# A change to a kernel

A Trainium2 kernel in raw Bass. Each change is traced through the code before it is run; then its result is given, and at the end why.

## The inputs

From the reference program:

~~~python
D_MODEL = 1024
BATCH = 1
SEQ = 1024
DEPTH = 2
GRID_W = 64
D_ATTN = D_MODEL // 2
D_HGRN = D_MODEL // 4
D_CONV = D_MODEL - D_ATTN - D_HGRN
HEAD_DIM = 64
N_HEADS = D_ATTN // HEAD_DIM
N_KV_HEADS = 2
KV_GROUP = N_HEADS // N_KV_HEADS
ROPE_THETA = 10000.0
Q_BLOCK = 128
HGRN_HEAD_DIM = 64
HGRN_HEADS = D_HGRN // HGRN_HEAD_DIM
HGRN_CHUNK = 64
F_MIN = 1e-6
CONV_WIDTH = 31
CONV_PAD = (CONV_WIDTH - 1) // 2
D_FF = ((8 * D_MODEL // 3 + 255) // 256) * 256
EPS = 1e-6
LN_EPS = 1e-5
SPLITS = (D_ATTN, N_KV_HEADS * HEAD_DIM, N_KV_HEADS * HEAD_DIM,
          D_HGRN, D_HGRN, D_HGRN, D_HGRN, D_HGRN, D_CONV, D_CONV)
D_IN_PROJ = int(sum(SPLITS))
SPLIT_IDX = tuple(int(c) for c in np.cumsum(SPLITS)[:-1])
kernel_name = "hybrid_attn_hgrn2_conformer_encoder"
_drawn_inputs = setup_inputs
def setup_inputs(seed: int = 0) -> dict:
    key = jax.random.key(seed)
    ks = jax.random.split(key, 24)
    f32 = jnp.float32
    def gain(k, shape):
        return 1.0 + 0.02 * jax.random.normal(k, shape, f32)
    def bias(k, shape):
        return 0.02 * jax.random.normal(k, shape, f32)
    def dense(k, shape, fan_in):
        return jax.random.normal(k, shape, f32) * fan_in ** -0.5
    return {
        "x": jax.random.normal(ks[0], (BATCH, SEQ, D_MODEL), f32),
        "mix_norm_w": gain(ks[1], (DEPTH, D_MODEL)),
        "w_in": dense(ks[2], (DEPTH, D_MODEL, D_IN_PROJ), D_MODEL),
        "q_norm_w": gain(ks[3], (DEPTH, HEAD_DIM)),
        "k_norm_w": gain(ks[4], (DEPTH, HEAD_DIM)),
        "hgrn_lb_logits": 0.5 * jax.random.normal(ks[5], (DEPTH, 2, D_HGRN), f32),
        "hgrn_gnorm_w": gain(ks[6], (DEPTH, HGRN_HEAD_DIM)),
        "conv_dw_w": dense(ks[7], (DEPTH, CONV_WIDTH, D_CONV), CONV_WIDTH),
        "conv_dw_b": bias(ks[8], (DEPTH, D_CONV)),
        "conv_ln_w": gain(ks[9], (DEPTH, D_CONV)),
        "conv_ln_b": bias(ks[10], (DEPTH, D_CONV)),
        "conv_pw_w": dense(ks[11], (DEPTH, D_CONV, D_CONV), D_CONV),
        "conv_pw_b": bias(ks[12], (DEPTH, D_CONV)),
        "attn_out_norm_w": gain(ks[13], (DEPTH, D_ATTN)),
        "conv_out_norm_w": gain(ks[14], (DEPTH, D_CONV)),
        "w_out": dense(ks[15], (DEPTH, D_MODEL, D_MODEL), D_MODEL),
        "ffn_norm_w": gain(ks[16], (DEPTH, D_MODEL)),
        "w_gate": dense(ks[17], (DEPTH, D_MODEL, D_FF), D_MODEL),
        "w_up": dense(ks[18], (DEPTH, D_MODEL, D_FF), D_MODEL),
        "w_down": dense(ks[19], (DEPTH, D_FF, D_MODEL), D_FF),
    }
def setup_inputs(seed=0):
    import zlib
    import numpy as np
    out = dict(_drawn_inputs(seed))
    spreads = {}
    factors = {'q_norm_w': 4.278,
     'k_norm_w': 4.7,
     'hgrn_gnorm_w': 8.0,
     'conv_ln_w': 4.287,
     'conv_ln_b': 4.122,
     'attn_out_norm_w': 3.235,
     'conv_out_norm_w': 5.447,
     'ffn_norm_w': 3.748,
     'conv_pw_b': 4.9}
    for name, (base, spread) in spreads.items():
        noise = np.random.default_rng([zlib.crc32(name.encode()), seed]).standard_normal(out[name].shape)
        drawn = base * np.exp(spread * noise) if base else spread * noise
        out[name] = __import__('jax').numpy.asarray(drawn.astype(out[name].dtype))
    for name, factor in factors.items():
        out[name] = (out[name] * factor).astype(out[name].dtype)
    return out
~~~

## The kernel

This version passes the check below. Parts that the changes do not touch are left out, as marked.

~~~python
from contextlib import ExitStack
import numpy as np
import concourse.bass as bass
from concourse import mybir
ALU = mybir.AluOpType
ACT = mybir.ActivationFunctionType
AX = mybir.AxisListType
F32 = mybir.dt.float32
F32R = mybir.dt.float32r
U8 = mybir.dt.uint8
U32 = mybir.dt.uint32
BF16 = mybir.dt.bfloat16
P = 128
DEPTH = 2
S = 1024
D = 1024
KT = D // P
HALF = 512
HD = 64
D_ATTN, D_HGRN, D_CONV = 512, 256, 256
N_KV = 2
GRID_W = 64
ROPE_THETA = 10000.0
CONV_WIDTH = 31
PAD = CONV_WIDTH // 2
D_FF = 2816
FT = D_FF // P
# ... lines 28 to 35 stand in the diff
            6, 7, 12, 13,
            14, 15)
GROUPS = (8, 8, 6)
N_IN, N_OUT = len(IN_ORDER), D // P
JOBS = N_IN + N_OUT + sum(2 * g + N_OUT for g in GROUPS)
JOB_OUT = N_IN
JOB_FFN = JOB_OUT + N_OUT
# ... lines 43 to 51 left out
def build(nc, x_in, w8, w6, vecs, lb_in, pw_in, consts, cos_sin_in, masks_in, y):
    with ExitStack() as ctx:
        base = [16512]
        def at(name, offset, shape, dt=F32):
            return nc.alloc_sbuf_tensor_at(name, shape, dt, offset=offset)
        def sb(name, shape, dt=F32, size=4):
            off = base[0]
            n = size
            for d in shape[1:]:
                n *= d
            base[0] += (n + 31) // 32 * 32
            return at(name, off, shape, dt)
        def sem(name):
            return ctx.enter_context(nc.semaphore(name))
        X0 = base[0]
        X = sb("x_res", [P, KT, S])
        H0 = base[0]
        HH = sb("h_hi", [P, KT, S], F32R)
        HL = sb("h_lo", [P, KT, S], F32R)
        WR = sb("w_raw", [P, 2, KT, P])
        WH = sb("w_hi", [P, 2, KT, P], F32R)
        WL = sb("w_lo", [P, 2, KT, P], F32R)
        cst = sb("consts", [P, NCONST])
        vec_all = sb("vec_all", [P, DEPTH, NVEC])
# ... lines 76 to 82 stand in the diff
        lb = sb("lb", [P, 8])
        small = sb("small", [P, 16])
        negmax = sb("negmax", [P, 64])
# ... lines 86 to 92 stand in the diff
        AL = at("act_lo", A0 + 32768, [P, 8, S], F32R)
        T0 = at("tmp0", A0 + 65792, [P, S])
        T1 = at("tmp1", A0 + 65792 + 4096, [P, S])
        cos_sin = at("cos_sin", A0 + 65792, [P, 2, S])
        cos, sin = cos_sin[:, 0, :], cos_sin[:, 1, :]
# ... lines 98 to 104 stand in the diff
        SN = at("gate_k", A0 + 8448 + 16384, [P, 4, S])
        QV = at("hgrn_qv", A0 + 8448 + 32768, [P, 4, S])
        G = at("hgrn_g", A0 + 8448 + 49152, [P, 2, S])
        QKV = at("qkv", X0, [P, 6, S])
        CA = at("conv_acc", X0 + 24576, [P, 2, S])
        RQ = at("rope_rs", A0 + 8448, [P, S])
# ... lines 111 to 130 stand in the diff
        KLL = at("k_lo", off, [P, N_KV, S], F32R); off += 8192
        QS = at("q_stack", off, [P, 2, HALF], F32R); off += 4096
        assert off <= H0 + 65536 - 8192
        off = A0 + 8448
        VST = at("v_stack", off, [P, KT, N_KV, 2, HD], F32R); off += 8192
        PTH = at("pt_hi", off, [P, 2, HALF], F32R); off += 4096
        PTL = at("pt_lo", off, [P, 2, HALF], F32R); off += 4096
        OT = at("o_tmp", off, [HD, HALF]); off += 2048
# ... lines 139 to 142 left out
        B01 = ctx.enter_context(nc.psum_tensor("b01", [P, 2, HALF], F32))
        B23 = ctx.enter_context(nc.psum_tensor("b23", [P, 2, HALF], F32))
        B45 = ctx.enter_context(nc.psum_tensor("b45", [P, 2, HALF], F32))
        B67 = ctx.enter_context(nc.psum_tensor("b67", [P, 2, HALF], F32))
        JP = (B01, B23)
        def flat(t):
            return t[:, :, :].rearrange("p a b -> p (a b)")
# ... lines 150 to 170 left out
        s_rsq = sem("rope_square")
        s_rst = sem("rope_stat")
        s_rrt = sem("rope_root")
        s_rn = sem("rope_normed")
        s_rr = sem("rope_rotated")
        s_rd = sem("rope_done")
        s_dw = sem("dw_step")
# ... lines 178 to 197 stand in the diff
        s_kq = sem("k_split_hi")
        s_kl2 = sem("k_split_lo")
        s_kd = sem("k_dup")
        s_vt = sem("v_transposed")
        s_vh = sem("v_hi")
        s_vl = sem("v_lo")
        s_qh = sem("q_hi")
        s_ql2 = sem("q_lo")
        s_as = sem("attn_scores")
        s_mx = sem("attn_max")
        s_ex = sem("attn_exp")
        s_ri = sem("attn_rinv")
        s_pn = sem("attn_p_pool")
        s_pm = sem("attn_p_dve")
        s_pt = sem("attn_pt")
        s_pth = sem("attn_pt_hi")
        s_ptl = sem("attn_pt_lo")
        s_pv = sem("attn_pv")
        s_ot = sem("attn_o_lo")
        s_oo = sem("attn_o_done")
        def wait_alone(eng, s, value):
# ... lines 219 to 231 stand in the diff
            sp.dma_start(X[:, :, :], x_in).then_inc(s_x, 16)
            for dst, src in ((cst[:], consts), (vec_all[:], vecs), (lbl[:], lb_in), (pw_all[:], pw_in),
                             (mask_f32[:], masks_in)):
                sp.dma_start(dst, src).then_inc(s_const, 16)
            for s in counters:
                sp.sem_inc(s, 1)
# ... lines 238 to 240 left out
            def stream(l, jobs, first_job, first_block, src):
                kt = src.shape[2] // P
                view = src.rearrange("j p (k c) -> j p k c", k=kt)
                with sp.Fori(0, jobs // 2) as j:
                    for slot in range(2):
                        blk = first_block + 2 * j + slot
# ... lines 247 to 261 left out
        def _(pool):
            pool.memset(small[:, 8:9], 0.0).then_inc(s_split, 1)
            pool.memset(small[:, 9:10], 0.0).then_inc(s_split, 1)
            def split(slot, job):
                ge(pool, s_whi, job + 1)
                pool.tensor_tensor(WL[:, slot, :, :], WR[:, slot, :, :], WH[:, slot, :, :].bitcast(F32),
                                   ALU.subtract).then_inc(s_split, 1)
            split(0, 0)
            def splits(l, first_job, jobs):
                with pool.Fori(0, jobs // 2) as j:
                    split(1, l * JOBS + first_job + 2 * j + 1)
                    split(0, l * JOBS + first_job + 2 * j + 2)
            with pool.Fori(0, DEPTH) as l:
# ... lines 275 to 293 stand in the diff
                    pool.tensor_scalar(PB[:, u % 2, 0, :], PB[:, u % 2, 0, :], rinv[:, n:n + 1], None,
                                       ALU.mult).then_inc(s_pn, 1)
                splits(l, JOB_OUT, N_OUT)
                first = JOB_FFN
                pairs = 0
                for gi, g in enumerate(GROUPS):
                    with pool.Fori(0, g) as j:
# ... lines 301 to 304 left out
                        pool.tensor_tensor(AL[:, bass.ds(j, 1), :].rearrange("p o s -> p (o s)"), T1[:, :],
                                           AH[:, bass.ds(j, 1), :].rearrange("p o s -> p (o s)").bitcast(F32),
                                           ALU.subtract).then_inc(s_al, 1)
# ... lines 308 to 311 left out
        def _(act):
            def round_hi(slot, job, count, done):
                act.wait_ge(s_raw[slot], count)
                ge(act, s_job, done)
                act.copy(WH[:, slot, :, :], WR[:, slot, :, :]).then_inc(s_whi, 1)
            round_hi(0, 0, 16, 0)
            def next_hi(par, pair, job):
                ge(act, s_job, job)
                if par == 0:
                    act.wait_ge(s_raw[1], (pair + 1) * 16)
                    act.copy(WH[:, 1, :, :], WR[:, 1, :, :]).then_inc(s_whi, 1)
                else:
                    act.wait_ge(s_raw[0], (pair + 2) * 16)
                    act.copy(WH[:, 0, :, :], WR[:, 0, :, :]).then_inc(s_whi, 1)
# ... lines 326 to 332 left out
            def norm_hi(l, n):
                ge(act, s_stat, l * 2 + n + 1)
                act.activation(RS[:, :], flat(B45), ACT.Sqrt, bias=small[:, 1:2], scale=1.0 / D).then_inc(s_root, 1)
# ... lines 336 to 357 left out
            act.activation(lbl[:, :, :], lbl[:, :, :], ACT.Exp).then_inc(s_lbe, 1)
            with act.Fori(0, DEPTH) as l:
                norm_hi(l, 0)
                act.dma_start(cos_sin[:, :, :], cos_sin_in).then_inc(s_rope, 16)
                def to_qkv(j, par, ps):
                    act.copy(QKV[:, bass.ds(2 * j + par, 1), :].rearrange("p o s -> p (o s)"), ps).then_inc(s_free[par], 1)
# ... lines 364 to 370 left out
                for t in range(5):
                    ge(act, s_rst, l * 5 + t)
                    act.activation(RQ2[:, :], QKV[:, t, :], ACT.Square).then_inc(s_rsq, 1)
                    ge(act, s_rst, l * 5 + t + 1)
                    ge(act, s_rn, l * 5 + t)
                    act.activation(RQ[:, :], flat(B45), ACT.Sqrt, bias=small[:, 2:3] if t < 4 else small[:, 1:2],
                                   scale=1.0 if t < 4 else 1.0 / HD).then_inc(s_rrt, 1)
                def gates(j, par, ps):
                    i = bass.ds(2 * j + par, 1)
                    act.activation(SF[:, i, :].rearrange("p o s -> p (o s)"), ps, ACT.Sigmoid)
                    act.activation(SN[:, i, :].rearrange("p o s -> p (o s)"), ps, ACT.Sigmoid,
                                   scale=-1.0).then_inc(s_free[par], 1)
                ge(act, s_rd, l * 5 + 5)
                job_pairs(l, 10, 4, gates, gates)
                def to_qv(j, par, ps):
                    act.copy(QV[:, bass.ds(2 * j + par, 1), :].rearrange("p o s -> p (o s)"), ps).then_inc(s_free[par], 1)
                job_pairs(l, 14, 4, to_qv, to_qv)
                def to_g(j, par, ps):
                    act.activation(G[:, par, :], ps, ACT.Silu).then_inc(s_free[par], 1)
                job_pairs(l, 18, 2, to_g, to_g)
# ... lines 391 to 420 stand in the diff
                    act.activation(NR[:, t, :], flat(ps), ACT.Sqrt, bias=small[:, 1:2],
                                   scale=1.0 / HD).then_inc(s_ta, 1)
                ge(act, s_tv, tv + 2)
                act.activation(SQT[:, 0:2, :], CA[:, :, :], ACT.Square).then_inc(s_ta, 1)
                ge(act, s_tp, tp + 4)
                act.activation(NR[:, 0, :], flat(B23), ACT.Sqrt, bias=small[:, 3:4],
                               scale=1.0 / D_CONV).then_inc(s_ta, 1)
# ... lines 428 to 431 left out
                ins.then_inc(s_ta, 1)
# ... lines 433 to 437 left out
                ins.then_inc(s_ta, 1)
                ge(act, s_tp, tp + 6)
                act.activation(NR[:, 0, :], flat(B01), ACT.Sqrt, bias=small[:, 1:2],
                               scale=1.0 / D_CONV).then_inc(s_ta, 1)
                act.drain()
                for g in range(N_KV):
                    act.copy(KHH[64 * g:64 * g + 64, g, :], QKV[64 * g:64 * g + 64, 4, :]).then_inc(s_kq, 1)
                act.drain()
                for g in range(N_KV):
                    o = 64 - 64 * g
                    act.copy(KHH[o:o + 64, g, :], KHH[64 * g:64 * g + 64, g, :].bitcast(F32)).then_inc(s_kd, 1)
                ge(act, s_kl2, l * 2 + 2)
                for g in range(N_KV):
                    o = 64 - 64 * g
                    act.copy(KLL[o:o + 64, g, :], KLL[64 * g:64 * g + 64, g, :].bitcast(F32)).then_inc(s_kd, 1)
                ge(act, s_vt, l + 1)
                act.copy(VST[:, :, :, 0, :], B67[:, :, :].rearrange("p a (b g e) -> p (a b) g e", g=N_KV, e=HD)).then_inc(s_vh, 1)
                def q_hi(u):
# ... lines 456 to 459 left out
                    act.copy(QS[r, u % 2, :], QKV[r, t, h * HALF:(h + 1) * HALF]).then_inc(s_qh, 1)
# ... lines 461 to 492 left out
                for n, (k, src) in enumerate(MIX):
                    if n == 4:
                        ge(act, s_tp, tp + 7)
                        act.activation(NR[:, 0, :], flat(B45), ACT.Sqrt, bias=small[:, 1:2],
                                       scale=1.0 / D_ATTN).then_inc(s_ta, 1)
# ... lines 498 to 501 left out
                    act.copy(HH[:, k, :], src).then_inc(s_mh, 1)
# ... lines 503 to 505 left out
                first, pairs = JOB_FFN, 0
                for gi, g in enumerate(GROUPS):
                    with act.Fori(0, g) as j:
# ... lines 509 to 513 left out
                        act.activation(T0[:, :], flat(B01), ACT.Silu).then_inc(s_free[0], 1)
# ... lines 515 to 517 left out
                        act.copy(AH[:, bass.ds(j, 1), :].rearrange("p o s -> p (o s)"), T1[:, :]).then_inc(s_ah, 1)
# ... lines 519 to 528 left out
        def _(dve):
            SUB, MUL, ADD = ALU.subtract, ALU.mult, ALU.add
            def mul(out, a, b):
                return dve.tensor_tensor(out, a, b, MUL)
            dve.memset(small[:, 1:2], EPS)
            dve.memset(small[:, 2:3], EPS * HD)
# ... lines 535 to 542 stand in the diff
                dve.drain()
                ge(dve, s_sq, i + 1)
                dve.tensor_tensor(ACC[:, :], ACC[:, :], SQ[:, :], ADD).then_inc(s_acc, 1)
            dve.wait_ge(s_x, 16)
            for k in range(KT):
                add_square(k)
# ... lines 549 to 558 left out
            dve.tensor_copy(small[:, 8:9], ll[:, 0, 0:1]).then_inc(s_small, 1)
# ... lines 560 to 605 left out
            with dve.Fori(0, DEPTH) as l:
# ... lines 607 to 618 left out
                def glu(j, par, ps):
                    ge(dve, s_free[0], l * (JOBS // 2) + 3 + j + 1)
                    u = U[:, bass.ds(j, 1), PAD:PAD + S].rearrange("p o s -> p (o s)")
                    dve.tensor_tensor(u, ps, u, MUL).then_inc(s_free[1], 1)
                job_pairs(l, 6, 4, None, glu)
                dve.wait_ge(s_rope, (l + 1) * 16)
                for t in range(5):
# ... lines 626 to 629 left out
                    dve.scalar_tensor_tensor(src, src, col("qn" if t < 4 else "kn"), RQ[:, :], MUL, MUL).then_inc(s_rn, 1)
# ... lines 631 to 634 left out
                    dve.tensor_tensor(src, src, RT[:, :], ADD).then_inc(s_rd, 1)
                dve.drain()
                for w in range(CONV_WIDTH):
                    for t in range(2):
# ... lines 639 to 645 left out
                        ins.then_inc(s_dw, 1)
                dve.drain()
                for par in range(2):
                    ge(dve, s_free[par], l * (JOBS // 2) + 7)
                for dt in range(4):
                    dve.tensor_scalar(SF[:, dt, :], SF[:, dt, :], lb[:, 4 + dt:5 + dt], lb[:, dt:dt + 1], MUL, ADD)
                    dve.tensor_scalar(SN[:, dt, :], SN[:, dt, :], lb[:, 4 + dt:5 + dt], None, MUL)
# ... lines 653 to 660 stand in the diff
                for dt in range(4):
                    run = SF[:, dt, :] if dt < 2 else SF[:, dt, ::-1]
# ... lines 663 to 729 stand in the diff
                dve.reciprocal(NR[:, :, :], NR[:, :, :])
                dve.drain()
                dve.scalar_tensor_tensor(HO[:, :, :], HO[:, :, :], col("hgn"), NR[:, :, :], MUL, MUL)
                dve.drain()
                mul(HO[:, :, :], HO[:, :, :], G[:, :, :]).then_inc(s_tv, 1)
                ge(dve, s_tp, tp + 3)
                for t in range(2):
                    ins = dve.scalar_tensor_tensor(CA[:, t, :], flat(B01), -1.0 / D_CONV, CA[:, t, :], MUL, ADD)
                ins.then_inc(s_tv, 1)
# ... lines 739 to 743 left out
                ins.then_inc(s_tv, 1)
# ... lines 745 to 749 left out
                ins.then_inc(s_tv, 1)
                dve.drain()
                ge(dve, s_kq, l * 2 + 2)
                for g in range(N_KV):
                    r = slice(64 * g, 64 * g + 64)
                    dve.tensor_tensor(KLL[r, g, :], QKV[r, 4, :], KHH[r, g, :].bitcast(F32), SUB).then_inc(s_kl2, 1)
                ge(dve, s_vh, l + 1)
                dve.tensor_tensor(VST[:, :, :, 1, :], B67[:, :, :].rearrange("p a (b g e) -> p (a b) g e", g=N_KV, e=HD),
                                  VST[:, :, :, 0, :].bitcast(F32), SUB).then_inc(s_vl, 1)
                def q_lo(u):
# ... lines 760 to 762 left out
                    dve.tensor_tensor(QS[o, u % 2, :], QKV[r, t, h * HALF:(h + 1) * HALF],
                                      QS[r, u % 2, :].bitcast(F32), SUB).then_inc(s_ql2, 1)
                def o_sum(u):
                    t, par, h = u // 4, (u // 2) % 2, u % 2
                    ge(dve, s_ot, l * 16 + u + 1)
                    dve.tensor_tensor(QKV[64 * par:64 * par + 64, t, h * HALF:(h + 1) * HALF],
                                      B67[0:64, u % 2, :], OT[:, :], ADD).then_inc(s_oo, 1)
# ... lines 770 to 824 left out
                first, pairs = JOB_FFN, 0
# ... lines 826 to 843 left out
        def _(pe):
# ... lines 845 to 849 left out
            def jobs(l, first, count, xh, xl, order, s_k, k0, each=None):
                with pe.Fori(0, count // 2) as j:
                    for par in range(2):
# ... lines 853 to 855 left out
                        last = len(order) - 1
# ... lines 857 to 869 left out
            with pe.Fori(0, DEPTH) as l:
# ... lines 871 to 874 left out
                for t in range(6):
                    if t < 5:
# ... lines 877 to 879 left out
                        full(B45, head_ones, RQ2[:, :]).then_inc(s_rst, 1)
                    if t > 0:
                        ge(pe, s_rn, l * 5 + t)
                        ge(pe, s_rd, l * 5 + t - 1)
                        full(B67, rot, QKV[:, t - 1, :]).then_inc(s_rr, 1)
                jobs(l, 10, 4, HH, HL, order, s_hl, l * 16)
                jobs(l, 14, 4, HH, HL, order, s_hl, l * 16)
# ... lines 887 to 930 stand in the diff
                full(B67, head_ones, SQT[:, 1, :]).then_inc(s_tp, 1)
                ge(pe, s_dw, (l + 1) * 2 * CONV_WIDTH)
                full(B01, ones, CA[:, 0, :], True, False)
                full(B01, ones, CA[:, 1, :], False, True).then_inc(s_tp, 1)
                ge(pe, s_ta, ta + 4)
                full(B23, ones, SQT[:, 0, :], True, False)
                full(B23, ones, SQT[:, 1, :], False, True).then_inc(s_tp, 1)
# ... lines 938 to 941 left out
                ins.then_inc(s_tp, 1)
                ge(pe, s_ta, ta + 7)
                full(B01, ones, SQT[:, 0, :], True, False)
                full(B01, ones, SQT[:, 1, :], False, True).then_inc(s_tp, 1)
# ... lines 946 to 948 left out
                ins.then_inc(s_vt, 1)
                ge(pe, s_ta, ta + 8)
                ge(pe, s_kd, (l + 1) * 4)
                def pv(v, kt):
# ... lines 953 to 963 left out
                    ins.then_inc(s_pv, 1)
                for u in range(18):
                    v = u - 1
                    for m in range(4):
# ... lines 968 to 978 left out
                        if 0 <= v < 16:
                            for kt in (2 * m, 2 * m + 1):
# ... lines 981 to 989 left out
                                ins.then_inc(s_pt, 1)
# ... lines 991 to 999 left out
                ins.then_inc(s_tp, 1)
# ... lines 1001 to 1003 left out
                first, pairs = JOB_FFN, 0
# ... lines 1005 to 1010 left out
def _tables():
# ... lines 1012 to 1015 left out
    half = HD // 2
# ... lines 1017 to 1024 left out
                a = h * 64 + q * 32 + i
                rot[a + 16, a] = -1.0
                rot[a, a + 16] = 1.0
    ones = np.ones((P, P), f)
    heads = np.zeros((P, P), f)
    heads[:64, :64] = heads[64:, 64:] = 1.0
# ... lines 1031 to 1043 stand in the diff
    from concourse.bass_utils import run_bass_kernel_spmd
    a = {k: np.asarray(v) for k, v in inputs.items()}
    def blocks(w, cols=None, rows=KT):
        n = w.shape[1] // P
        b = w.reshape(rows, P, n, P).transpose(2, 1, 0, 3).reshape(n, P, rows * P)
        return b if cols is None else b[list(cols)]
# ... lines 1050 to 1069 left out
    consts, cos_sin, masks = _tables()
# ... lines 1071 to 1087 left out
~~~

## The check

Each version is built for the chip and then run in the instruction-level simulator with its race detector on. The run must end, and the outputs must be finite and agree with the reference within bounds. A version can fail by a data race, a semaphore race, a deadlock, NaN or inf, wrong values, a read of memory that it has not written, or a refusal by the build. The simulator fills memory that was never written with NaN and refuses most reads of bytes that still belong to an earlier tile.

## Change 1, to the kernel above

~~~diff
--- before.py
+++ after.py
@@ -28,8 +28,10 @@
 EPS, LN_EPS, F_MIN = 1e-6, 1e-5, 1e-6
 C = 128
 NC = S // C
-LEVELS = 6
-BLOCKS = (128, 64, 32, 16, 8)
+STEPS = 2 * NC
+LEAF = 8
+BLOCKS = (128, 64, 32, 16)
+Q_START, Q_LEAF, RECT, K_LEAF, K_END, V_SLOT, SLOTS = 0, 1, 2, 6, 7, 8, 9
 IN_ORDER = (0, 1, 2, 3, 4, 5,
             18, 16, 19, 17,
             8, 9, 10, 11,
@@ -76,7 +78,7 @@
         vec = sb("vec", [P, NVEC])
         pw_all = sb("pw_all", [P, DEPTH, 2 * D_CONV])
         pw = sb("pw", [P, 2, D_CONV])
-        masks = sb("masks", [P, 2, LEVELS, C], U8, 1)
+        masks = sb("masks", [P, 2, 3, C], U8, 1)
         keep = sb("keep", [P, S], BF16, 2)
         lbl = sb("lb_logits", [P, DEPTH, 4])
         lb_all = sb("lb_all", [P, DEPTH, 8])
@@ -86,7 +88,7 @@
         rowsum = sb("rowsum", [P, 64])
         rinv = sb("rinv", [P, 64])
         state = sb("state", [P, 4, P])
-        dec = sb("dec", [P, 2, 2])
+        dec = sb("dec", [P, 4, 2])
         rot, ones, head_ones, ident = (cst[:, i * P:(i + 1) * P] for i in range(4))
         A0 = base[0]
         AH = at("act_hi", A0, [P, 8, S], F32R)
@@ -98,7 +100,7 @@
         SQ, ACC = T0, T1
         RS = at("rs", A0, [P, S])
         HT = at("h_tmp", A0 + 4096, [P, 3, S])
-        mask_f32 = at("mask_f32", A0, [P, 2, LEVELS, C])
+        mask_f32 = at("mask_f32", A0, [P, 2, 3, C])
         UW = 1056
         U = at("conv_u", A0, [P, 2, UW])
         SF = at("gate_b", A0 + 8448, [P, 4, S])
@@ -111,20 +113,13 @@
         RT = at("rope_t", A0 + 8448 + 4096, [P, S])
         RQ2 = at("rope_sq", A0 + 8448 + 8192, [P, S])
         off = H0
-        EX, QL, KL, KIN, QB, TOK, MS = [], [], [], [], [], [], []
-        for d in range(2):
-            EX.append(at(f"ex{d}", off, [P, 2, 7, C])); off += 7168
-            QL.append(at(f"ql{d}", off, [P, 2, LEVELS, C])); off += 6144
-            KL.append(at(f"kl{d}", off, [P, 2, LEVELS, C])); off += 6144
-            KIN.append(at(f"kin{d}", off, [P, 4, C])); off += 2048
-            QB.append(at(f"qb{d}", off, [P, 2, C])); off += 1024
-            TOK.append(at(f"tok{d}", off, [P, 4, C])); off += 2048
-            MS.append(at(f"ms{d}", off, [P, 4, C])); off += 2048
-        E2 = []
-        for d in range(2):
-            E2.append(at(f"e2{d}", off, [P, 2, 2, C])); off += 2048
-        HO = at("hgrn_o", off, [P, 2, S]); off += 8192
-        assert off <= H0 + 65536
+        EX, TOK, MS = [], [], []
+        for b in range(4):
+            EX.append(at(f"ex{b}", off, [P, SLOTS, 2, C])); off += SLOTS * 1024
+            TOK.append(at(f"tok{b}", off, [P, 2, 2, C])); off += 2048
+            MS.append(at(f"ms{b}", off, [P, 2, 2, C])); off += 2048
+        off = H0 + 65536 - 8192
+        HO = at("hgrn_o", off, [P, 2, S])
         off = H0
         PB = at("probs", off, [P, 2, 4, S]); off += 32768
         KHH = at("k_hi", off, [P, N_KV, S], F32R); off += 8192
@@ -178,20 +173,21 @@
         s_gf = sem("gate_f")
         s_gl = sem("gate_log")
         s_gb = sem("gate_sum")
-        s_d = [sem("diff_fw"), sem("diff_bw")]
-        s_e = [sem("exp_fw"), sem("exp_bw")]
-        s_ql = [sem("ql_fw"), sem("ql_bw")]
-        s_kl = [sem("kl_fw"), sem("kl_bw")]
-        s_tr = [sem("tr_fw"), sem("tr_bw")]
-        s_tok = [sem("tok_fw"), sem("tok_bw")]
+        s_hd = sem("hgrn_diff")
+        s_pd = sem("hgrn_diff_pool")
+        s_he = sem("hgrn_exp")
+        s_qm = sem("hgrn_q_mul")
+        s_km = sem("hgrn_k_mul")
+        s_tr = sem("hgrn_transposed")
+        s_tok = sem("hgrn_tok")
         s_sc = sem("hgrn_scores")
-        s_cp = sem("hgrn_scores_taken")
-        s_ho = [sem("ho_fw"), sem("ho_bw")]
-        s_hof = [sem("ho_taken_fw"), sem("ho_taken_bw")]
+        s_rc = sem("hgrn_halves_copied")
+        s_cp = sem("hgrn_masked_copied")
+        s_ho = sem("hgrn_out")
+        s_st = sem("hgrn_state")
         s_ta = sem("tail_act")
         s_tv = sem("tail_dve")
         s_tp = sem("tail_pe")
-        s_kv = [sem("kv_fw"), sem("kv_bw")]
         s_mf = sem("mix_attn_f32")
         s_mh = sem("mix_hi")
         s_ml = sem("mix_lo")
@@ -219,13 +215,22 @@
             eng.wait_ge(s, value)
             eng.sem_inc(s_passed, 1)
         counters = [s_whi, s_job, *s_free, s_acc, s_sq, s_stat, s_root, s_ht, s_hh, s_hl, s_ah, s_al, s_small, s_lbe,
-                    s_rsq, s_rst, s_rrt, s_rn, s_rr, s_rd, s_dw, s_gf, s_gl, s_gb, *s_d, *s_e, *s_ql, *s_kl, *s_tr,
-                    *s_tok, s_sc, *s_ho, *s_hof, s_ta, s_tv, s_tp, *s_kv, s_mf, s_mh, s_ml, s_kq, s_kl2, s_kd, s_vt,
-                    s_vh, s_vl, s_qh, s_ql2, s_as, s_mx, s_ex, s_ri, s_pn, s_pm, s_pt, s_pth, s_ptl, s_pv, s_ot, s_oo]
+                    s_rsq, s_rst, s_rrt, s_rn, s_rr, s_rd, s_dw, s_gf, s_gl, s_gb, s_hd, s_pd, s_he, s_qm, s_km, s_tr,
+                    s_tok, s_sc, s_rc, s_cp, s_ho, s_st, s_ta, s_tv, s_tp, s_mf, s_mh, s_ml, s_kq, s_kl2, s_kd,
+                    s_vt, s_vh, s_vl, s_qh, s_ql2, s_as, s_mx, s_ex, s_ri, s_pn, s_pm, s_pt, s_pth, s_ptl, s_pv, s_ot,
+                    s_oo]
         def ge(eng, s, count):
             eng.wait_ge(s, count + 1)
         def ge_alone(eng, s, count):
             wait_alone(eng, s, count + 1)
+        def tokens(j, b):
+            n, d = 2 * j + b // 2, b % 2
+            start = n * C if d == 0 else S - C - n * C
+            return start, start + C - 1 if d == 0 else start
+        def halves(ap, size, d, later):
+            v = ap.rearrange("p t (n q) -> p t n q", q=size)
+            upper = later == (d == 0)
+            return v[:, :, :, size // 2:] if upper else v[:, :, :, :size // 2]
         block = ctx.enter_context(nc.Block())
         @block.sync
         def _(sp):
@@ -275,19 +280,45 @@
                 splits(l, 0, N_IN)
                 ge(pool, s_gb, l + 1)
                 ge_alone(pool, s_job, l * JOBS + N_IN)
-                with pool.Fori(0, NC) as i:
-                    for d in range(2):
-                        n = l * NC + i
-                        tok = bass.ds(i * C, C) if d == 0 else bass.ds(S - C - i * C, C)
-                        ge(pool, s_ho[d], n)
-                        ge_alone(pool, s_e[d], n + 1)
-                        for t in range(2):
-                            pool.tensor_tensor(KL[d][:, t, :, :], EX[d][:, t, 1:7, :],
-                                               SN[:, 2 * d + t, tok].unsqueeze(1).to_broadcast([P, LEVELS, C]),
-                                               ALU.mult)
-                        pool.tensor_tensor(KIN[d][:, 0:2, :], E2[d][:, 0, :, :], SN[:, 2 * d:2 * d + 2, tok], ALU.mult)
-                        pool.tensor_tensor(QB[d][:, :, :], E2[d][:, 1, :, :], QV[:, 0:2, tok], ALU.mult)
-                        pool.tensor_copy(KIN[d][:, 2:4, :], QV[:, 2:4, tok]).then_inc(s_kl[d], 1)
+                def exponents(j, b):
+                    start, last = tokens(j, b)
+                    d = b % 2
+                    f = SF[:, 2 * d:2 * d + 2, bass.ds(start, C)]
+                    blocks = f.rearrange("p t (n q) -> p t n q", q=LEAF)
+                    mid = LEAF // 2 - 1 + d
+                    pool.tensor_tensor(EX[b][:, K_LEAF, :, :].rearrange("p t (n q) -> p t n q", q=LEAF),
+                                       blocks[:, :, :, mid:mid + 1].to_broadcast([P, 2, C // LEAF, LEAF]), blocks,
+                                       ALU.subtract)
+                    pool.tensor_tensor(EX[b][:, K_END, :, :],
+                                       SF[:, 2 * d:2 * d + 2, bass.ds(last, 1)].to_broadcast([P, 2, C]), f,
+                                       ALU.subtract).then_inc(s_pd, 1)
+                def keys(j, b):
+                    start, _ = tokens(j, b)
+                    d, tok = b % 2, bass.ds(start, C)
+                    k = SN[:, 2 * d:2 * d + 2, tok]
+                    ge_alone(pool, s_he, l * STEPS + 4 * j + b + 1)
+                    pool.tensor_copy(EX[b][:, V_SLOT, :, :], QV[:, 2:4, tok])
+                    pool.tensor_tensor(EX[b][:, K_LEAF:K_END + 1, :, :], EX[b][:, K_LEAF:K_END + 1, :, :],
+                                       k.unsqueeze(1).to_broadcast([P, 2, 2, C]), ALU.mult)
+                    for z, size in enumerate(BLOCKS):
+                        part = halves(EX[b][:, RECT + z, :, :], size, d, False)
+                        ins = pool.tensor_tensor(part, part, halves(k, size, d, False), ALU.mult)
+                    ins.then_inc(s_km, 1)
+                for b in range(3):
+                    exponents(0, b)
+                keys(0, 0)
+                keys(0, 1)
+                def step(j, b, ahead):
+                    if b + 3 < ahead:
+                        ge_alone(pool, s_ho, l * STEPS + 4 * j + b)
+                        exponents(j + (b + 3) // 4, (b + 3) % 4)
+                    if b + 2 < ahead:
+                        keys(j + (b + 2) // 4, (b + 2) % 4)
+                with pool.Fori(0, STEPS // 4 - 1) as j:
+                    for b in range(4):
+                        step(j, b, 8)
+                for b in range(4):
+                    step(STEPS // 4 - 1, b, 4)
                 for u in range(16):
                     n = u * 4
                     ge_alone(pool, s_ri, l * 64 + n + 1)
@@ -391,30 +422,39 @@
                 act.drain()
                 ge(act, s_gf, l + 1)
                 act.activation(SF[:, :, :], SF[:, :, :], ACT.Ln).then_inc(s_gl, 1)
-                with act.Fori(0, NC) as i:
-                    for d in range(2):
-                        n = l * NC + i
-                        start = i * C if d == 0 else S - C - i * C
-                        tok = bass.ds(start, C)
-                        last = bass.ds(start + C - 1 if d == 0 else start, 1)
-                        ge(act, s_d[d], n + 1)
-                        ge(act, s_hof[d], n)
-                        act.activation(EX[d][:, :, 6, :], EX[d][:, :, 0, :], ACT.Exp)
-                        act.activation(EX[d][:, :, 1:6, :], EX[d][:, :, 1:6, :], ACT.Exp, scale=-1.0)
-                        act.activation(E2[d][:, 0, :, :], E2[d][:, 0, :, :], ACT.Exp, scale=-1.0)
-                        act.activation(E2[d][:, 1, :, :], SF[:, 2 * d:2 * d + 2, tok], ACT.Exp)
-                        act.activation(dec[:, d, :].unsqueeze(2), SF[:, 2 * d:2 * d + 2, last], ACT.Exp)
-                        act.drain()
-                        act.activation(EX[d][:, :, 0, :], EX[d][:, :, 0, :], ACT.Exp, scale=-1.0).then_inc(s_e[d], 1)
-                    for d in range(2):
-                        n = l * NC + i
-                        ge(act, s_tr[d], n + 1)
-                        ge(act, s_ho[d], n)
-                        act.copy(flat(TOK[d]), B67[:, d, :]).then_inc(s_tok[d], 1)
+                def decays(j, b):
+                    start, last = tokens(j, b)
+                    d, k = b % 2, l * STEPS + 4 * j + b
+                    ge(act, s_hd, k + 1)
+                    ge(act, s_pd, k + 1)
+                    act.activation(EX[b][:, Q_LEAF:K_END + 1, :, :], EX[b][:, Q_LEAF:K_END + 1, :, :], ACT.Exp)
+                    act.activation(dec[:, b, :].unsqueeze(2), SF[:, 2 * d:2 * d + 2, bass.ds(last, 1)], ACT.Exp)
+                    act.activation(EX[b][:, Q_START, :, :], SF[:, 2 * d:2 * d + 2, bass.ds(start, C)],
+                                   ACT.Exp).then_inc(s_he, 1)
+                for b in range(3):
+                    decays(0, b)
+                def step(j, b, ahead):
+                    d, k = b % 2, l * STEPS + 4 * j + b
+                    ge(act, s_tr, k + 1)
+                    act.copy(TOK[b][:, :, :, :].rearrange("p a t c -> p (a t c)"), B67[:, 1, :]).then_inc(s_tok, 1)
+                    ge(act, s_sc, 3 * k + 1)
+                    for z, size in ((0, 128), (1, 64)):
+                        for first in range(0, C, size):
+                            lo, hi = slice(first, first + size // 2), slice(first + size // 2, first + size)
+                            r, c = (lo, hi) if d == 0 else (hi, lo)
+                            ins = act.copy(MS[b][r, :, :, c], B01[r, :, 2 * z * C:2 * (z + 1) * C].rearrange(
+                                "p a (t c) -> p a t c", t=2)[:, :, :, c])
+                    ins.then_inc(s_rc, 1)
+                    if b + 3 < ahead:
+                        decays(j + (b + 3) // 4, (b + 3) % 4)
+                with act.Fori(0, STEPS // 4 - 1) as j:
+                    for b in range(4):
+                        step(j, b, 8)
+                for b in range(4):
+                    step(STEPS // 4 - 1, b, 4)
                 act.drain()
                 ta, tv, tp = l * 10, l * 4, l * 7
-                ge(act, s_hof[0], (l + 1) * NC)
-                ge(act, s_hof[1], (l + 1) * NC)
+                ge(act, s_st, (l + 1) * STEPS)
                 act.activation(SQT[:, 0:2, :], HO[:, :, :], ACT.Square).then_inc(s_ta, 1)
                 for t, ps in ((0, B45), (1, B67)):
                     ge(act, s_tp, tp + 1 + t)
@@ -535,8 +575,6 @@
             dve.memset(small[:, 3:4], LN_EPS)
             dve.memset(small[:, 4:5], 0.0)
             dve.memset(ACC[:, :], 0.0)
-            dve.memset(small[:, 5:6], 0.0).then_inc(s_cp, 1)
-            dve.memset(small[:, 6:7], 0.0).then_inc(s_cp, 1)
             dve.drain()
             dve.memset(small[:, 7:8], 0.0).then_inc(s_small, 1)
             def add_square(i):
@@ -653,8 +691,8 @@
                 dve.drain()
                 dve.tensor_scalar(SF[:, :, :], SF[:, :, :], F_MIN, None, ALU.max).then_inc(s_gf, 1)
                 ge(dve, s_job, l * JOBS + N_IN)
-                for d in range(2):
-                    dve.memset(MS[d][:, :, :], 0.0)
+                for b in range(4):
+                    dve.memset(MS[b][:, :, :, :], 0.0)
                 dve.memset(HO[:, :, :], 0.0)
                 dve.memset(state[:, :, :], 0.0)
                 ge(dve, s_gl, l + 1)
@@ -663,67 +701,70 @@
                     ins = dve.tensor_tensor_scan(run, keep[:, :], run, 0.0, MUL, ADD)
                 dve.drain()
                 dve.memset(small[:, 7:8], 0.0).then_inc(s_gb, 1)
-                with dve.Fori(0, NC) as i:
-                    n = l * NC + i
-                    for d in range(2):
-                        start = i * C if d == 0 else S - C - i * C
-                        tok = bass.ds(start, C)
-                        b = SF[:, 2 * d:2 * d + 2, tok]
-                        ge_alone(dve, s_kl[d], n)
-                        nb = C // 4
-                        bb = b.rearrange("p t (n q) -> p t n q", q=4)
-                        ref = bb[:, :, :, 1 + d:2 + d].to_broadcast([P, 2, nb, 4])
-                        dve.tensor_tensor(EX[d][:, :, 0, :].rearrange("p t (n q) -> p t n q", q=4), ref, bb, SUB)
-                        for lev, size in enumerate(BLOCKS):
-                            nb = C // size
-                            bb = b.rearrange("p t (n q) -> p t n q", q=size)
-                            at_ref = size // 2 - 1 + d
-                            ref = bb[:, :, :, at_ref:at_ref + 1].to_broadcast([P, 2, nb, size])
-                            dve.tensor_tensor(EX[d][:, :, 1 + lev, :].rearrange("p t (n q) -> p t n q", q=size),
-                                              bb, ref, SUB)
-                        last = bass.ds(start + C - 1 if d == 0 else start, 1)
-                        dve.tensor_tensor(E2[d][:, 0, :, :], b, SF[:, 2 * d:2 * d + 2, last].to_broadcast([P, 2, C]), SUB)
-                        dve.drain()
-                        bits = EX[d][:, :, 1:6, :].bitcast(U32)
-                        dve.tensor_scalar(bits, bits, 0x7FFFFFFF, None, ALU.bitwise_and).then_inc(s_d[d], 1)
-                    for d in range(2):
-                        start = i * C if d == 0 else S - C - i * C
-                        tok = bass.ds(start, C)
-                        ge(dve, s_e[d], n + 1)
+                def exponents(j, b):
+                    start, _ = tokens(j, b)
+                    d = b % 2
+                    f = SF[:, 2 * d:2 * d + 2, bass.ds(start, C)]
+                    blocks = f.rearrange("p t (n q) -> p t n q", q=LEAF)
+                    mid = LEAF // 2 - 1 + d
+                    dve.tensor_tensor(EX[b][:, Q_LEAF, :, :].rearrange("p t (n q) -> p t n q", q=LEAF), blocks,
+                                      blocks[:, :, :, mid:mid + 1].to_broadcast([P, 2, C // LEAF, LEAF]), SUB)
+                    for z, size in enumerate(BLOCKS):
+                        mid, nb = size // 2 - 1 + d, C // size
+                        ref = f.rearrange("p t (n q) -> p t n q", q=size)[:, :, :, mid:mid + 1]
+                        ref = ref.to_broadcast([P, 2, nb, size // 2])
+                        for later in (True, False):
+                            out, part = halves(EX[b][:, RECT + z, :, :], size, d, later), halves(f, size, d, later)
+                            one, two = (part, ref) if later else (ref, part)
+                            ins = dve.tensor_tensor(out, one, two, SUB)
+                    ins.then_inc(s_hd, 1)
+                def queries(j, b):
+                    start, _ = tokens(j, b)
+                    d = b % 2
+                    q = QV[:, 0:2, bass.ds(start, C)]
+                    ge(dve, s_he, l * STEPS + 4 * j + b + 1)
+                    mul(EX[b][:, Q_START:Q_LEAF + 1, :, :], EX[b][:, Q_START:Q_LEAF + 1, :, :],
+                        q.unsqueeze(1).to_broadcast([P, 2, 2, C]))
+                    for z, size in enumerate(BLOCKS):
+                        part = halves(EX[b][:, RECT + z, :, :], size, d, True)
+                        ins = mul(part, part, halves(q, size, d, True))
+                    ins.then_inc(s_qm, 1)
+                for b in range(3):
+                    exponents(0, b)
+                queries(0, 0)
+                queries(0, 1)
+                def step(j, b, ahead):
+                    d, k = b % 2, l * STEPS + 4 * j + b
+                    ge(dve, s_rc, k + 1)
+                    for n, (ps, m, part) in enumerate(((B23, 1, 0), (B23, 2, 1), (B45, 0, 0))):
+                        if n != 1:
+                            ge(dve, s_sc, 3 * k + 2 + n // 2)
+                        ge_alone(dve, s_cp, 3 * k + n)
+                        dve.copy_predicated(
+                            MS[b][:, :, :, :], masks[:, d, m, :].unsqueeze(1).unsqueeze(1).to_broadcast([P, 2, 2, C]),
+                            ps[:, :, 2 * part * C:2 * (part + 1) * C].rearrange("p a (t c) -> p a t c", t=2)).then_inc(s_cp, 1)
+                    if b + 3 < ahead:
+                        ge_alone(dve, s_ho, k)
+                        exponents(j + (b + 3) // 4, (b + 3) % 4)
+                    tok = bass.ds(tokens(j, b)[0], C)
+                    dve.drain()
+                    ge_alone(dve, s_ho, k + 1)
+                    dve.tensor_tensor(HO[:, :, tok], B67[:, 0, 0:2 * C].rearrange("p (t c) -> p t c", t=2),
+                                      HO[:, :, tok], ADD)
+                    for p in range(2):
+                        r = slice(64 * p, 64 * p + 64)
                         for t in range(2):
-                            ins = mul(QL[d][:, t, :, :], EX[d][:, t, 0:6, :],
-                                      QV[:, t, tok].unsqueeze(1).to_broadcast([P, LEVELS, C]))
-                        ins.then_inc(s_ql[d], 1)
-                    for d in range(2):
-                        ge(dve, s_ho[d], n)
-                        for half in range(2):
-                            blk = n * 4 + 2 * d + half
-                            for c in range(6):
-                                z, t = c // 2, c % 2
-                                if z == 0:
-                                    ge(dve, s_sc, blk * 2 + t + 1)
-                                wait_alone(dve, s_cp, blk * 6 + c + 1)
-                                dve.copy_predicated(
-                                    MS[d][:, 2 * t:2 * t + 2, :],
-                                    masks[:, d, 3 * half + z, :].unsqueeze(1).to_broadcast([P, 2, C]),
-                                    JP[t][:, :, z * C:(z + 1) * C]).then_inc(s_cp, 1)
-                    for d in range(2):
-                        start = i * C if d == 0 else S - C - i * C
-                        tok = bass.ds(start, C)
-                        ge(dve, s_ho[d], n + 1)
-                        ps = B45[:, d, 0:2 * C].rearrange("p (t c) -> p t c", t=2)
-                        dve.tensor_tensor(HO[:, :, tok], ps, HO[:, :, tok], ADD)
-                        for p in range(2):
-                            r, c = slice(64 * p, 64 * p + 64), slice(64 * p, 64 * p + 64)
-                            mul(state[r, 2 * d:2 * d + 2, c], state[r, 2 * d:2 * d + 2, c],
-                                dec[r, d, :].unsqueeze(2).to_broadcast([64, 2, 64]))
-                        dve.drain()
-                        for p in range(2):
-                            r, c = slice(64 * p, 64 * p + 64), slice(64 * p, 64 * p + 64)
-                            kv = B67[r, d, 0:2 * P].rearrange("p (t c) -> p t c", t=2)[:, :, c]
-                            ins = dve.tensor_tensor(state[r, 2 * d:2 * d + 2, c], kv, state[r, 2 * d:2 * d + 2, c], ADD)
-                        dve.drain()
-                        dve.memset(small[:, 7:8], 0.0).then_inc(s_hof[d], 1)
+                            c = (2 + t) * C + 64 * p
+                            own = state[r, 2 * d + t, r]
+                            ins = dve.scalar_tensor_tensor(own, own, dec[r, b, t:t + 1], B67[r, 0, c:c + 64], MUL, ADD)
+                    ins.then_inc(s_st, 1)
+                    if b + 2 < ahead:
+                        queries(j + (b + 2) // 4, (b + 2) % 4)
+                with dve.Fori(0, STEPS // 4 - 1) as j:
+                    for b in range(4):
+                        step(j, b, 8)
+                for b in range(4):
+                    step(STEPS // 4 - 1, b, 4)
                 dve.drain()
                 ta, tv, tp = l * 10, l * 4, l * 7
                 ge(dve, s_ta, ta + 3)
@@ -887,44 +928,54 @@
                 jobs(l, 18, 2, HH, HL, order, s_hl, l * 16)
                 for par in range(2):
                     ge_alone(pe, s_free[par], l * (JOBS // 2) + N_IN // 2)
-                with pe.Fori(0, NC) as i:
-                    n = l * NC + i
-                    for d in range(2):
-                        ge(pe, s_kl[d], n + 1)
-                        ge(pe, s_hof[d], n)
-                        for z in range(4):
-                            ins = pe.transpose(B67[:, d, z * C:(z + 1) * C], KIN[d][:, z, :], ident)
-                        ins.then_inc(s_tr[d], 1)
-                    for d in range(2):
-                        ge(pe, s_ql[d], n + 1)
-                        for half in range(2):
-                            for t in range(2):
-                                blk = n * 4 + 2 * d + half
-                                pe.wait_ge(s_cp, blk * 6 + t + 1)
-                                for p in range(2):
-                                    r = slice(64 * p, 64 * p + 64)
-                                    for z in range(3):
-                                        lev = 3 * half + z
-                                        kslot = 5 if lev == 0 else lev - 1
-                                        ins = pe.matmul(JP[t][:, p, z * C:(z + 1) * C], KL[d][r, t, kslot, :],
-                                                        QL[d][r, t, lev, :], start=True, stop=True)
-                                ins.then_inc(s_sc, 1)
-                    for d in range(2):
-                        ge(pe, s_tok[d], n + 1)
-                        for t in range(2):
-                            pe.matmul(B67[:, d, t * P:(t + 1) * P], TOK[d][:, t, :], TOK[d][:, 2 + t, :],
-                                      start=True, stop=True)
-                        for t in range(2):
-                            out = B45[:, d, t * C:(t + 1) * C]
-                            pe.matmul(out, state[:, 2 * d + t, :], QB[d][:, t, :], start=True, stop=False,
-                                      skip_group_check=True)
-                            if t == 0:
-                                pe.wait_ge(s_cp, (n * 2 + d + 1) * 12 + 2)
-                            for p in range(2):
-                                r = slice(64 * p, 64 * p + 64)
-                                ins = pe.matmul(out[r, :], TOK[d][:, 2 + t, r], MS[d][:, 2 * t + p, :],
-                                                start=False, stop=True, skip_group_check=True)
-                        ins.then_inc(s_ho[d], 1)
+                def scores(ps, part, b, key_slot, query_slot):
+                    for t in range(2):
+                        for p in range(2):
+                            r = slice(64 * p, 64 * p + 64)
+                            c = (2 * part + t) * C
+                            ins = pe.matmul(ps[:, p, c:c + C], EX[b][r, key_slot, t, :], EX[b][r, query_slot, t, :],
+                                            start=True, stop=True)
+                    return ins
+                def begin(j, b):
+                    k = l * STEPS + 4 * j + b
+                    ge(pe, s_km, k + 1)
+                    ge(pe, s_tok, k)
+                    for z in range(4):
+                        ins = pe.transpose(B67[:, 1, z * C:(z + 1) * C], EX[b][:, K_END + z // 2, z % 2, :], ident)
+                    ins.then_inc(s_tr, 1)
+                    ge(pe, s_qm, k + 1)
+                    ge(pe, s_rc, k)
+                    scores(B01, 0, b, RECT, RECT)
+                    scores(B01, 1, b, RECT + 1, RECT + 1).then_inc(s_sc, 1)
+                begin(0, 0)
+                def step(j, b, ahead):
+                    d, k = b % 2, l * STEPS + 4 * j + b
+                    ge(pe, s_cp, 3 * k)
+                    scores(B23, 0, b, RECT + 2, RECT + 2)
+                    scores(B23, 1, b, RECT + 3, RECT + 3).then_inc(s_sc, 1)
+                    scores(B45, 0, b, K_LEAF, Q_LEAF).then_inc(s_sc, 1)
+                    ge(pe, s_tok, k + 1)
+                    ge(pe, s_st, k)
+                    for t in range(2):
+                        pe.matmul(B67[:, 0, (2 + t) * C:(3 + t) * C], TOK[b][:, 0, t, :], TOK[b][:, 1, t, :],
+                                  start=True, stop=True)
+                    if b + 1 < ahead:
+                        begin(j + (b + 1) // 4, (b + 1) % 4)
+                    for t in range(2):
+                        pe.matmul(B67[:, 0, t * C:(t + 1) * C], state[:, 2 * d + t, :], EX[b][:, Q_START, t, :],
+                                  start=True, stop=False, skip_group_check=True)
+                        if t == 0:
+                            ge(pe, s_cp, 3 * k + 3)
+                        for p in range(2):
+                            r = slice(64 * p, 64 * p + 64)
+                            ins = pe.matmul(B67[r, 0, t * C:(t + 1) * C], TOK[b][:, 1, t, r], MS[b][:, p, t, :],
+                                            start=False, stop=True, skip_group_check=True)
+                    ins.then_inc(s_ho, 1)
+                with pe.Fori(0, STEPS // 4 - 1) as j:
+                    for b in range(4):
+                        step(j, b, 8)
+                for b in range(4):
+                    step(STEPS // 4 - 1, b, 4)
                 ta, tv, tp = l * 10, l * 4, l * 7
                 ge(pe, s_ta, ta + 1)
                 full(B45, head_ones, SQT[:, 0, :]).then_inc(s_tp, 1)
@@ -1031,13 +1082,13 @@
     consts = np.concatenate([rot, ones, heads, np.eye(P, dtype=f)], axis=1)
     cos_sin = np.stack([np.cos(ang), np.sin(ang)], axis=1).astype(f)
     s, t = np.meshgrid(np.arange(C), np.arange(C), indexing="ij")
-    masks = np.zeros((P, 2, LEVELS, C), f)
+    masks = np.zeros((P, 2, 3, C), f)
     for d in range(2):
         first, later = (s, t) if d == 0 else (t, s)
-        masks[:, d, 0] = (s // 4 == t // 4) & (first <= later)
-        for lev, size in enumerate(BLOCKS):
+        masks[:, d, 0] = (s // LEAF == t // LEAF) & (first <= later)
+        for n, size in ((1, 32), (2, 16)):
             same = s // size == t // size
-            masks[:, d, 1 + lev] = same & (first % size < size // 2) & (later % size >= size // 2)
+            masks[:, d, n] = same & (first % size < size // 2) & (later % size >= size // 2)
     return consts, cos_sin, masks
 def kernel(**inputs):
     import concourse.bacc as bacc
~~~

### Trace

1. Hunks in order.
 - Constants: `STEPS = 16`, `LEAF = 8`, `BLOCKS` loses 8, nine `EX` slot names.
 - `masks` and `mask_f32` go from 6 to 3 levels; `dec` becomes `[P, 4, 2]`.
 - Four buffers each of `EX`, `TOK`, `MS` at H0; `HO` is pinned at H0+57344.
 - Semaphores: one per hand-off; `s_cp` joins `counters`. Helpers `tokens` and `halves`.
 - Pool: `exponents` and `keys`. ACT: `decays`, `TOK` and rectangle copies. DVE: `exponents`, `queries`, predicated copies, `HO` and `state`. PE: `begin` and `step` over B01, B23, B45, B67.
 - Two DVE memsets that incremented `s_cp` are removed. `_tables` builds masks for 8, 32 and 16.

2. Space. One `EX` is 9*2*128*4 = 9216 = `SLOTS * 1024` bytes; `TOK` and `MS` are 2048 each. Four sets take 4*13312 = 53248, below the 57344 where `HO` begins. The old layout put `HO` at 2*26624 + 4096 = 57344 too, so its address is unchanged. `masks` shrinks by 768 bytes and `dec` grows by 16. Nothing overlaps.

3. Are all pairs covered, once? Blocks 128, 64, 32, 16 and leaf 8 tile the causal triangle. ACT copies z=0 (128) and z=1 (64) from B01; DVE takes mask 1 (32) from B23 part 0, mask 2 (16) from part 1, mask 0 (leaf) from B45. PE fills those with `RECT`, `RECT + 1`, `RECT + 2`, `RECT + 3`, and `K_LEAF` against `Q_LEAF`. For d=0 `halves(..., later=True)` is the upper half and the reference is index size/2-1. For d=1 later is the lower half and the reference is index size/2, the last earlier token of the reversed scan. ACT's `r, c = (lo, hi) if d == 0 else (hi, lo)` puts the earlier tokens on the partitions. Positions outside the pattern stay zero from `dve.memset(MS[b]...)`, and buffer b always has the same d. Coverage is exact.

4. Could the exponents overflow? Rectangle terms are later minus reference, or reference minus earlier, of a falling sum, hence at most 0. This also replaces the old absolute-value trick. `K_END` is last minus f, at most 0. A leaf term can be positive over at most 4 log gates. Were every gate at `F_MIN` (-13.8), that gives e^55, still finite, and a masked-off product could exceed fp32. The gates are sigmoids of projections with unit-scale `w_in` and a norm gain near 1, so single logs are around -5 at worst and the exponents around 20. Finite, with small relative error.

5. Is each slot written before it is read? ACT's Exp reads slots 1 to 7: `Q_LEAF` and `RECT` 2-5 (both halves) from DVE, 6 and 7 from Pool. It waits for both: `ge(act, s_hd, k + 1)` and `ge(act, s_pd, k + 1)`. Slot 0 is ACT's own output from SF. Slot 8 is Pool's `tensor_copy` from QV. PE transposes `K_END + z // 2`, that is 7, 7, 8, 8, after `s_km`. So yes.

6. Reuse of buffers. At step k both exponent functions write buffer (b+3)%4, last used by step k-1, after `s_ho` reaches k, meaning step k-1's final matmul. At k=5 the target is step 8's buffer 0, used by step 4; five completions are steps 0-4. ACT's overwrite follows `s_hd`, so it inherits that order. `TOK[b]` and `MS[b]` at step k follow `s_tr` and `s_sc` from `begin(k)`, which PE issues in step k-1, after step k-4. The Trainium skill's TensorEngine page states matmuls start and complete in program order. `dec[b]` was read by DVE in step k-4; the exponents that release ACT come later on the DVE queue, which the PSUM page calls strict FIFO. Closed.

7. Semaphore counts. `s_sc` per step: 3k+1 from `begin`, 3k+2 for B23, 3k+3 for B45, and `begin(k+1)` only then. ACT waits 3k+1; DVE waits `3 * k + 2 + n // 2`, giving 3k+2 at n=0 and 3k+3 at n=2. `s_cp` rises three per step; DVE waits 3k+n before copy n, ordering its own read-modify-writes of `MS`. With l=1, k begins at 16 and `s_cp` at 48 = 3*16. The removed memsets supplied offsets of 2; the startup `sem_inc` with `ge`'s +1 replaces them. Each counter is incremented by a single engine after startup. Consistent.

8. PSUM banks. B01 is rewritten in `begin(k+1)` after `ge(pe, s_rc, k+1)`, ACT's last rectangle copy. B23 and B45 are rewritten in step k+1 after `s_cp` 3(k+1). B67 bank 1 (transposes) waits on `s_tok`; B67 bank 0 waits on `ge(pe, s_st, k)`, which follows both DVE reads of step k-1. In `scores` the 64-row tiles p=0 and p=1 write different banks. Can zero regions spoil bank 0? kv t=0, kv t=1, then output t=0 start plus accumulations, then t=1 start. The t=1 start clears bits only, and t=0 is already finished, so no sum is lost.

9. DVE read-after-write on `state` and `HO`: step k reads state last written in step k-2. Each step has `dve.drain()` before `ge_alone(dve, s_ho, k + 1)`, separating these from earlier writes; the initial memsets are drained before `s_gb`. The four `scalar_tensor_tensor` calls touch disjoint diagonal blocks, and off-diagonal blocks stay zero. `dec` is ordered because `queries(k)` waited for `s_he`, raised after the `dec` activation.

10. Deadlock? First trips: DVE and Pool issue exponents 0-2, ACT decays 0-2, keys and queries 0-1, then PE `begin(0)`. Step 0: ACT copies `TOK` and rectangles; PE fills B23 and B45; DVE copies, then makes exponents(3) with `s_ho` at 0. PE's `begin(1)` needs km 2, qm 2, tok 1, rc 1, all available without `s_ho` 1. At middle step k, PE's `begin(k+1)` needs queries(k+1), issued at DVE step k-1 after `s_ho` k: earlier on PE. Decays(k+3) need exponents(k+3), which need `s_ho` k and copies that depend on step k's scores, issued before `begin(k+1)`. No cycle. Last: j=3 with `ahead` 4 produces exponents 15 at b=0, keys and queries 14, 15 at b=0, 1, and `begin` through 15. Totals are 16 per layer, matching `ge(act, s_st, (l + 1) * STEPS)`.

11. Operand legality. `halves` and leaf views have three free dimensions, as do `[P, 2, 2, C]` operands. Pool touches only SBUF. The state update has one PSUM tensor input, and `own` and `dec` share partition start r. ACT's 32-row copies start at 0, 32, 64 or 96 on both sides. PSUM is read by ACT and DVE only. The predicated copy gains one broadcast dimension over the printed old form; mask, data and output shapes agree. Uses of `masks` in the left-out lines are not visible.

12. Hand-over. ACT's Square of `HO` waits for all `s_st`; the `HO` add precedes the state update on DVE. All users of EX, SN and QV precede `s_ho`, hence `s_st`, so tail tiles over SN and QV and attention tiles over H0 are safe.

13. Forecast: no fault found. The riskiest access is PE's reuse of B67 bank 0 for kv while DVE reads outputs and kv from the same bank; `ge(pe, s_st, k)` closes it. Remaining doubt lies in left-out lines and the wider predicated copy. A pass is expected.

Verdict before the run: it passes the check (chance of passing: 82 in 100).

### Result

The version passed the check.

## Why change 1 passed

A near version failed with a data race:

~~~text
PsumBankConflict: PSUM bank conflict (core 0): DVE READ(b45) and the earlier PE WRITE(b45) both use PSUM bank 4, partitions 0-31, and nothing orders them: the earlier instruction is PE instruction #1012 and engine DVE is only synchronized with PE instructions through #1006.
Prior Instruction I-6561 :  PE Matmult out=[dt.float32@b45_set+384:[[1024, 128], [1, 128]]] in=[dt.float32@consts_55_set+384:[[512, 128], [1, 128]], dt.float32@ex1_92_set+1920:[[2304, 128], [1, 128]]] start_tensor_calc=True stop_tensor_calc=True is_transpose=True tile_size=(128, 128) tile_position=(0, 0) 
[cut]
~~~

From that version to this one (the hunks that bear on the fault; 6 others are left out):

~~~diff
--- before.py
+++ after.py
@@ -439,5 +437,5 @@
                     d, k = b % 2, l * STEPS + 4 * j + b
                     ge(act, s_tr, k + 1)
-                    act.copy(TOK[b][:, :, :, :], B45[:, :, 2 * C:].rearrange("p a (t c) -> p a t c", t=2)).then_inc(s_tok, 1)
+                    act.copy(TOK[b][:, :, :, :].rearrange("p a t c -> p (a t c)"), B67[:, 1, :]).then_inc(s_tok, 1)
                     ge(act, s_sc, 3 * k + 1)
                     for z, size in ((0, 128), (1, 64)):
@@ -946,6 +942,5 @@
                     ge(pe, s_tok, k)
                     for z in range(4):
-                        c = (2 + z % 2) * C
-                        ins = pe.transpose(B45[:, z // 2, c:c + C], EX[b][:, K_END + z // 2, z % 2, :], ident)
+                        ins = pe.transpose(B67[:, 1, z * C:(z + 1) * C], EX[b][:, K_END + z // 2, z % 2, :], ident)
                     ins.then_inc(s_tr, 1)
                     ge(pe, s_qm, k + 1)
@@ -959,20 +954,20 @@
                     scores(B23, 0, b, RECT + 2, RECT + 2)
                     scores(B23, 1, b, RECT + 3, RECT + 3).then_inc(s_sc, 1)
+                    scores(B45, 0, b, K_LEAF, Q_LEAF).then_inc(s_sc, 1)
                     ge(pe, s_tok, k + 1)
-                    scores(B45, 0, b, K_LEAF, Q_LEAF).then_inc(s_sc, 1)
-                    ge_state(pe, k - 1)
+                    ge(pe, s_st, k)
                     for t in range(2):
-                        pe.matmul(B67[:, d, (2 + t) * C:(3 + t) * C], TOK[b][:, 0, t, :], TOK[b][:, 1, t, :],
+                        pe.matmul(B67[:, 0, (2 + t) * C:(3 + t) * C], TOK[b][:, 0, t, :], TOK[b][:, 1, t, :],
                                   start=True, stop=True)
-                    for t in range(2):
-                        pe.matmul(B67[:, d, t * C:(t + 1) * C], state[:, 2 * d + t, :], EX[b][:, Q_START, t, :],
-                                  start=True, stop=False, skip_group_check=True)
                     if b + 1 < ahead:
                         begin(j + (b + 1) // 4, (b + 1) % 4)
-                    ge(pe, s_cp, 3 * k + 3)
                     for t in range(2):
+                        pe.matmul(B67[:, 0, t * C:(t + 1) * C], state[:, 2 * d + t, :], EX[b][:, Q_START, t, :],
+                                  start=True, stop=False, skip_group_check=True)
+                        if t == 0:
+                            ge(pe, s_cp, 3 * k + 3)
                         for p in range(2):
                             r = slice(64 * p, 64 * p + 64)
-                            ins = pe.matmul(B67[r, d, t * C:(t + 1) * C], TOK[b][:, 1, t, r], MS[b][:, p, t, :],
+                            ins = pe.matmul(B67[r, 0, t * C:(t + 1) * C], TOK[b][:, 1, t, r], MS[b][:, p, t, :],
                                             start=False, stop=True, skip_group_check=True)
                     ins.then_inc(s_ho, 1)
~~~

The easiest place to break was the PSUM bank that receives the transposes in `begin`. PE runs `begin(k+1)` while DVE may still be copying step k's leaf scores out of B45. The waits before those transposes, `s_km` and `s_tok`, say nothing about that copy.

In the near version the transposes wrote `B45[:, z // 2, c:c + C]`, the upper columns of the banks holding the leaf scores. The message names a PE transpose at b45+384 reading ex1+1920. That is z=1: column 3*128, slot 7, second tile. DVE was ordered only through #1006. Six later instructions fit two key-value matmuls, two state matmuls and two transposes, so #1006 is likely the last leaf matmul. The DVE read is likely the predicated leaf copy; the printed part of the message does not name the instruction.

Here `B67[:, 1, z * C:(z + 1) * C]` gives the transposes a bank that only ACT reads in this loop, guarded by `ge(pe, s_tok, k)`. B45 holds only leaf scores, rewritten after `ge(pe, s_cp, 3 * k)`. Both directions of the `d`-indexed B67 now share bank 0, which `ge(pe, s_st, k)` makes safe.

The deciding rule, from the Trainium skill's PSUM page and the message, is that PE and DVE may not touch one bank and quadrant together, even at disjoint columns.

On a chip. No chip run of this version is shown, and a pass in the simulator leaves that open.

The trace in hindsight. The forecast was right. Step 8 decided it: it put the transposes in B67 bank 1 behind `s_tok`, and B45's rewrite behind `s_cp`. Step 7's words "Each counter is incremented by a single engine after startup" are false: `s_free[1]` is incremented by ACT in `to_qkv` and by DVE in `glu`. They hold for the counters this change adds. Step 1's "nine `EX` slot names" is a miscount: the line defines six slot names and the count `SLOTS`, for nine slots. Step 13 picked B67 bank 0 as the riskiest access; the near version broke on the transposes' bank instead. Step 4's bound of about -5 for a log gate was an estimate; the pass does not measure it and shows only that the outputs were finite and within bounds for the tested inputs. Step 13's open doubt about the wider predicated copy is settled for the build and simulator.

To carry over. When a pipelined PE loop starts the next step's transposes early, list for each PSUM bank every engine still reading any column of it, and check that a wait before the early write covers each reader, or that the bank has no other reader.
